# A change to a kernel

A Trainium2 kernel in raw Bass. Each change is traced through the code before it is run; then its result is given, and at the end why.

## The inputs

From the reference program:

~~~python
D_MODEL = 1024
BATCH = 1
SEQ = 512
DEPTH = 1
D_G = D_MODEL // 4
N_GROUPS = 5
D_MIX = N_GROUPS * D_G
N_SUB = 4
HEAD_DIM = D_G // N_SUB
CONV_A = 3
CONV_D = 31
CHUNK = 128
POOL_WINDOWS = (2, 4, 8, 16)
MEM_LEN = 256
LN_EPS = 1e-5
DEEPNORM_ALPHA = (2.0 * DEPTH) ** 0.25
DEEPNORM_BETA = (8.0 * DEPTH) ** -0.25
SPLIT_SIZES = (D_G, D_G, D_G, D_G, D_G, D_G, D_G, D_G, D_G, D_MIX)
D_IN = sum(SPLIT_SIZES)
SPLIT_OFFSETS = tuple(int(o) for o in np.cumsum(SPLIT_SIZES)[:-1])
DEPTH_2 = 2
N_MIXERS = 2
N_MLSTM = (DEPTH_2 + 1) // 2
N_HGRN = DEPTH_2 // 2
CHUNK_2 = 64
M_HEADS = 8
M_DV = D_MODEL // M_HEADS
M_DQK = M_DV // 2
M_QK = M_HEADS * M_DQK
M_V = M_HEADS * M_DV
M_PROJ = 2 * M_QK + 2 * M_V + 2 * M_HEADS
CONV_K = 4
IGATE_CAP = 15.0
HG_EXPAND = 128
HG_HEADS = D_MODEL // HG_EXPAND
HG_DK = HG_EXPAND
HG_DV = D_MODEL // HG_HEADS
HG_PROJ = 2 * HG_HEADS * HG_DK + 2 * D_MODEL
D_FF = 2816
N_EXPERTS = 8
TOP_K = 2
D_FF_EXPERT = D_FF // 2
EPS = 1e-6
NEG = -1e30
def setup_inputs(seed=0):
    out = dict(first_inputs(seed))
    for name, value in second_inputs(seed + 1).items():
        if name != "x":
            out[name + "_2"] = value
    return out
def setup_inputs(seed=0):
    import zlib
    import numpy as np
    out = dict(_drawn_inputs(seed))
    spreads = {}
    factors = {'mem': 3.363,
     'sg_ln_g': 8.0,
     'sg_ln_b': 8.0,
     'sg_b': 4.582,
     'pool_scale': 3.612,
     'cc_dw_b': 8.0,
     'cc_ln_g': 6.406,
     'cc_ln_b': 6.761,
     'w_kv': 3.581,
     'norm1_w_2': 5.624,
     'norm2_w_2': 3.582,
     'final_norm_w_2': 8.894,
     'm_i_bias_2': 8.0,
     'm_conv_b_2': 55.938,
     'm_norm_w_2': 8.0,
     'h_norm_w_2': 8.0}
    for name, (base, spread) in spreads.items():
        noise = np.random.default_rng([zlib.crc32(name.encode()), seed]).standard_normal(out[name].shape)
        drawn = base * np.exp(spread * noise) if base else spread * noise
        out[name] = __import__('jax').numpy.asarray(drawn.astype(out[name].dtype))
    for name, factor in factors.items():
        out[name] = (out[name] * factor).astype(out[name].dtype)
    return out
~~~

## The kernel

This version passes the check below. Parts that the changes do not touch are left out, as marked.

~~~python
import itertools
from contextlib import ExitStack
import concourse.bass as bass
from concourse import mybir
F32 = mybir.dt.float32
U32 = mybir.dt.uint32
ALU = mybir.AluOpType
ACT = mybir.ActivationFunctionType
AX = mybir.AxisListType.X
P = 128
S = 512
ST = S // P
D = 1024
KD = D // P
DG = 256
# ... lines 16 to 19 left out
FFE = FF // 2
KF = FF // P
KE = FFE // P
EXPERTS = 8
ALPHA = 2.0 ** 0.25
SLOTS = 8
SLOT = 11 * P
BANKS = 4
BIG = 1e30
COND = 1024
CHUNKS = 4
CAP = 192
CAPS = (CAP, 192, 160, 160, 144, 128, 128, 128)
FIRST = tuple(sum(CAPS[:r]) for r in range(EXPERTS))
GATHERS = -(-sum(CAPS) // P)
ROWS = GATHERS * P
# ... lines 36 to 54 left out
        self.sem, self.n = sem, 0
    def on(self, eng):
        def step(ins):
            self.n += 1
            ins.then_inc(self.sem, 1)
            eng.wait_ge(self.sem, self.n)
            return ins
        return step
class Stream:
    def __init__(self):
        self.uses, self.last, self.done = [0] * SLOTS, [0] * SLOTS, 0
# ... lines 66 to 68 left out
        plan.n, plan.kt, plan.dram, plan.base = n, kt, dram, base
        plan.done = self.done
# ... lines 71 to 83 left out
def rows(i, n):
    return slice(i * n, (i + 1) * n)
# ... lines 86 to 89 left out
        self.X = sb("x_res", [P, KD, S])
        self.HN = sb("x_norm", [P, KD, S])
        self.A = sb("act", [P, 32, S])
        self.W = sb("work", [P, 18, S])
        self.ring = sb("ring", [P, SLOTS, SLOT])
# ... lines 95 to 98 left out
        self.ones1024 = sb("ones1024", [P, P])
        self.ones = sb("ones", [P, P])
        self.lvl = sb("lvl", [P, 8, P], U32)
        self.more = sb("more", [P, 2, S])
# ... lines 103 to 127 left out
        self.ps = ctx.enter_context(nc.psum_tensor("banks", [P, 8, S], F32))
        self.loaded = [self.sem(f"slot{s}_loaded") for s in range(SLOTS)]
        self.blocks_done = self.sem("blocks_done")
        self.evac = self.sem("blocks_out")
        self.vlink, self.alink, self.glink = (Link(self.sem(n)) for n in ("dve_step", "act_step", "pool_step"))
# ... lines 133 to 140 left out
        self.stored = self.sem("stored")
        self.products, self.partials, self.combined, self.inputs, self.added = (self.sem("pair_" + n) for n in (
            "products", "partials", "weights_combined", "inputs_combined", "parts_added"))
# ... lines 144 to 151 left out
    def c(self, name):
        a, b = CCOL[name]
        return self.cst[:, a:b]
def load_first(m, sp, plan, last=SLOTS, first=0):
# ... lines 156 to 180 left out
    def one(b, s, use, block=block):
# ... lines 182 to 224 left out
        last = m.nc.tensor.matmul(out, lhs(k), rhs(k), start=(k == 0 and not onto), stop=(k == n - 1),
                                  skip_group_check=onto)
# ... lines 227 to 234 left out
def combine_inputs(m, eng, engine, act, sums, base, only=None):
# ... lines 236 to 238 left out
    if only in (None, S3):
        made(a11, a21, s3, ALU.subtract, S3)
    if only in (None, S1):
        made(a21, a22, s1, ALU.add, S1)
    if only in (None, S2):
        made(s1, a11, s2, ALU.subtract, S2)
    if only in (None, S4):
        made(a12, s2, s4, ALU.subtract, S4)
class Pairs:
    def __init__(self, m, plan, first, n, act, sums, banks, by_pool, tokens=(), sets=None):
        self.m, self.plan, self.first, self.n, self.act, self.sums, self.banks = m, plan, first, n, act, sums, banks
# ... lines 250 to 257 left out
        part = lambda q, i: m.ring[:, 4 * q + 2 * i:4 * q + 2 * i + 2, D + 2 * P:D + 3 * P]
# ... lines 259 to 389 left out
    def add(self, eng, j, which, to):
        m = self.m
        r1, r2, r3 = self.banks(j)
        a, b = to
        engine = m.nc.gpsimd if self.by_pool else m.nc.vector
        made = lambda out, x, y: give(eng, engine.tensor_tensor(self.halves(out), x, y, ALU.add), m.added,
                                      self.added_no(j, which))
        if which == C11:
            if self.by_pool:
                eng.wait_ge(m.partials, self.partial_no(j, self.OF_2))
                made(a[:, LO], self.halves(a[:, LO]), self.of_1)
            else:
                eng.wait_ge(m.products, self.product_no(j, P2))
                eng.wait_ge(m.partials, self.partial_no(j, self.OF_1))
                made(a[:, LO], self.halves(r3), self.of_1)
        elif which == C22:
            eng.wait_ge(m.partials, self.partial_no(j, self.OF_165))
            made(b[:, HI], self.halves(b[:, HI]), self.of_7)
        else:
            if self.by_pool:
                eng.wait_ge(m.partials, self.partial_no(j, self.OF_74))
                made(a[:, HI], self.halves(a[:, HI]), self.of_16)
            else:
                eng.wait_ge(m.products, self.product_no(j, P4))
                made(a[:, HI], self.halves(r2), self.of_16)
class Norm:
    def __init__(self, m, v, ones, sq, std, eps, centred, waits=True, bank=4):
# ... lines 417 to 420 left out
        self.v, self.ones, self.sq, self.std, self.eps, self.bank = v, ones, sq, std, eps, bank
# ... lines 422 to 429 left out
        bank, nt = m.ps[:, self.bank, :], self.n
# ... lines 431 to 436 left out
        bank = m.ps[:, self.bank + 1, :]
# ... lines 438 to 443 left out
    def square(self, m, act):
        if self.mean_k:
            act.wait_ge(m.norm_cent, self.mean_k)
        elif self.in_k:
            act.wait_ge(m.norm_in, self.in_k)
        m.nc.scalar.activation(self.sq, self.v, ACT.Square).then_inc(m.norm_sq, 1)
    def root(self, m, act, load=True):
        if load:
            m.nc.scalar.preload_act_table_set("natural_log_exp_and_others")
        act.wait_ge(m.norm_var, self.k)
        m.alink.on(act)(m.nc.scalar.activation(self.std, m.ps[:, self.bank + 1, :], ACT.Ln, bias=self.eps))
        m.nc.scalar.activation(self.std, self.std, ACT.Exp, scale=-0.5).then_inc(m.norm_std, 1)
# ... lines 456 to 463 left out
    def invert(self, m, dve):
        dve.wait_ge(m.norm_std, self.k)
    def spread(self, n=None):
        return self.std.unsqueeze(1).broadcast_to([P, n or self.n, S])
class TokenNorm:
    def __init__(self, m, layer, half, spread=True, sums=True):
        m.rms += sums
        m.rms_spreads += spread
        self.i, self.base, self.sums = m.rms, (m.rms - 1) * KD, (m.rms - 1) * (KD - 1)
        self.spread_n, self.scaled = m.rms_spreads, (m.rms_spreads - 1) * KD
        self.scale, self.shift = scale_of(m, layer, half), shift_of(m, layer, half)
        self.sq = m.W[:, 8:10, :]
        self.acc = m.W[:, 10, :]
        self.std, self.inv = m.small[:, 40:40 + ST], m.small[:, 44:44 + ST]
        self.bank = 6
    def square(self, m, act, k, x, bias=0.0):
        if k >= 2:
            act.wait_ge(m.rms_sum, self.sums + k - 1)
        m.nc.scalar.activation(self.acc if k == 0 else self.sq[:, k % 2, :], x, ACT.Square,
                               bias=bias).then_inc(m.rms_sq, 1)
    def add(self, m, pool, k):
        pool.wait_ge(m.rms_sq, self.base + k + 1)
        if k:
            pool.wait_ge(m.rms_sum, self.sums + k)
            m.nc.gpsimd.tensor_tensor(self.acc, self.acc, self.sq[:, k % 2, :], ALU.add).then_inc(m.rms_sum, 1)
        else:
            pool.sem_inc(m.rms_sum, 1)
    def stat(self, m, pe, parts):
        for n, (part, sem, count) in enumerate(parts):
            pe.wait_ge(sem, count)
            for t in range(ST):
                last = m.nc.tensor.matmul(m.ps[:, self.bank, t:t + 1], part[:, rows(t, P)], m.ones1024[:, 0:1],
                                          start=(n == 0 and t == 0), stop=(n == len(parts) - 1 and t == ST - 1))
        last.then_inc(m.rms_stat, 1)
# ... lines 498 to 500 left out
    def root(self, m, act):
        act.wait_ge(m.rms_stat, self.i)
        m.nc.scalar.activation(self.std, m.ps[:, self.bank, 0:ST], ACT.Sqrt, bias=m.c("eps6")).then_inc(m.rms_std, 1)
    def invert(self, m, dve):
        dve.wait_ge(m.rms_std, self.i)
        m.nc.vector.reciprocal(self.inv, self.std).then_inc(m.rms_inv, 1)
    def spread(self, m, pe):
        pe.wait_ge(m.rms_inv, self.i)
        for t in range(ST):
            last = m.nc.tensor.matmul(m.ps[:, 7, rows(t, P)], self.inv[:, t:t + 1].broadcast_to([P, P]), m.c("ident"),
                                      start=True, stop=True)
        last.then_inc(m.rms_spread, 1)
    def scale_tiles(self, m, dve):
        dve.wait_ge(m.rms_spread, self.spread_n)
        for k in range(KD):
            m.nc.vector.scalar_tensor_tensor(m.HN[:, k, :], m.X[:, k, :], self.scale(k), m.ps[:, 7, :], ALU.mult,
                                             ALU.mult).then_inc(m.rms_half, 1)
# ... lines 518 to 524 left out
def give(eng, ins, sem, count, by=1):
    ins.then_inc(sem, by)
    eng.wait_ge(sem, count)
DA, DGT, XC, XA, BA, CA, V, U, Q, GATE = 0, 2, 4, 6, 8, 10, 12, 14, 16, 18
YA, YB, YC, YD, YE = 0, 2, 4, 6, 8
# ... lines 530 to 534 left out
GROUPS, FIRST_GROUPS, EARLY_GROUPS, FIRST_CHUNKS, FFN_CHUNKS = 12 * D // COND, 3, 5, 4, 3
# ... lines 536 to 545 left out
        to = layer * 48 + half * 24 + 8
# ... lines 547 to 550 left out
        last = m.nc.tensor.matmul(m.ps[:, bank, c * 8 + j:c * 8 + j + 1], sums[:, rows(j, P)], m.ones[:, 0:1],
                                  start=True, stop=True)
    return last
def stage_first(m, a):
    nc, A, W, ps = m.nc, m.A, m.W, m.ps
# ... lines 556 to 560 left out
    sums = m.first_sums = wide(m.spare[:])
# ... lines 562 to 582 left out
    stat = lambda h, i: m.small[:, 16 * (h % 2) + 4 * i:16 * (h % 2) + 4 * i + 4]
# ... lines 584 to 741 left out
            def spread(c):
                pe.wait_ge(m.acc_ready, c + 1)
                spread_group(m, sums, 6, 0).then_inc(m.acc_done, 1)
# ... lines 745 to 926 left out
            def scale(j):
                for i in range(2):
                    h = 2 * j + i
                    dve.wait_ge(probs, h + 1)
                    step(nc.vector.reciprocal(ri(h), rs(h)))
                    give(dve, nc.vector.tensor_tensor(prob[i], prob[i],
                                                      ri(h).unsqueeze(2).broadcast_to([P, ST, MEM]), ALU.mult),
                         probs_scaled, h + 1)
# ... lines 935 to 1030 left out
    nc, X, W, A, ps = m.nc, m.X, m.W, m.A, m.ps
# ... lines 1032 to 1034 left out
    sums = [wide(A[:, 2 * i:2 * i + 2, :]) for i in range(CHUNKS, CHUNKS + EARLY_GROUPS - FIRST_GROUPS)]
# ... lines 1036 to 1038 left out
    sq, gsq = A[:, 12:14, :], A[:, 14:16, :]
    sq_sum, gsq_sum, xg_sum, xgb_sum, x_sum, total = (A[:, 16 + i, :] for i in range(6))
# ... lines 1041 to 1043 left out
    part, mean_g2, mean_gb, mean_b2 = cols[:, 32:35], cols[:, 36:37], cols[:, 37:38], cols[:, 38:39]
# ... lines 1045 to 1049 left out
    square, var, root, inv, shifted, first, cross, power = (small(i) for i in range(8))
    order = [2, 0, 3, 1, 4, 5, 6, 7]
    chunk_in, loaded_before = m.chunk_in, FIRST_GROUPS * KD // FIRST_CHUNKS
    summed, centred, squared, added, stat, spread_in, rooted, inverse, m.ln_rows, m.ln_biased = (
        m.sem("ln_" + n) for n in ("summed", "centred", "squared", "squares_added", "stat", "variance", "std", "inverse",
                                   "rows", "biased"))
# ... lines 1056 to 1135 left out
            def spread(bank, values):
                for t in range(ST):
                    last = nc.tensor.matmul(ps[:, bank, rows(t, P)], values[:, t:t + 1].broadcast_to([P, P]),
                                            m.c("ident"), start=True, stop=True)
                return last
# ... lines 1141 to 1274 left out
        last = m.nc.tensor.matmul(m.ps[:, b % BANKS, :], m.ring[:, s, rows(k, P)], act_in[:, k, :], start=(k == 0),
                                  stop=(k == kt - 1))
# ... lines 1277 to 1283 left out
def stage_m(m):
    nc, A, W, ps = m.nc, m.A, m.W, m.ps
# ... lines 1286 to 1308 left out
    with nc.Block() as block:
# ... lines 1310 to 1397 left out
        def _(act):
# ... lines 1399 to 1411 left out
            for k in range(KD):
# ... lines 1413 to 1417 left out
                nc.scalar.activation(m.HN[:, k, :], m.HN[:, k, :], ACT.Identity,
                                     bias=norm_in.shift(k)).then_inc(m.hn_ready, 1)
# ... lines 1420 to 1457 left out
        def _(pool):
# ... lines 1459 to 1467 left out
            def add_keys(h):
# ... lines 1469 to 1471 left out
                total, p = key_sum[:, h % 2, :], probs[h % 2]
# ... lines 1473 to 1576 left out
def stage_ffn(m):
    nc, A, W, X, HN, ps = m.nc, m.A, m.W, m.X, m.HN, m.ps
    up, down = m.plans["ffn_up"], m.plans["ffn_down"]
# ... lines 1580 to 1591 left out
    sums = [flat(A[:, 28 + 2 * i:30 + 2 * i, :]) for i in range(2)]
# ... lines 1593 to 1597 left out
    norm_out.sq, norm_out.acc = m.spare[:], work[:, 3 * a_dn:3 * a_dn + S]
    late, per = GROUPS - EARLY_GROUPS, 3
    pairs, outs = KF, KD // 2
    last = pairs - 1
# ... lines 1602 to 1611 left out
    bank = lambda j, i: ps[:, 3 * (j % 2) + i, 0:HALF]
    with nc.Block() as block:
# ... lines 1614 to 1769 left out
        def _(dve):
# ... lines 1771 to 1828 left out
            def add(d, half, value, done=0):
                x = X[:, d, half]
                made = nc.vector.scalar_tensor_tensor(x, value, gate(d), x, ALU.mult, ALU.add)
                if done:
                    give(dve, made, m.evac, down.done + done, 2)
                else:
                    step(made)
            for i in range(outs):
# ... lines 1837 to 1848 left out
                dve.wait_ge(m.blocks_done, down.done + 4 * i + 4)
# ... lines 1850 to 1862 left out
CROSS = [(0, 1), (2, 3), (1, 2), (1, 3), (0, 2), (0, 3)]
# ... lines 1864 to 1874 left out
def stage_h(m):
    nc, A, W, ps = m.nc, m.A, m.W, m.ps
# ... lines 1877 to 1881 left out
    lb_in, lb_exp, log_in, log_out, b_ready = (m.sem("h_" + n) for n in (
        "lb_in", "lb_exp", "log_in", "logs", "sums"))
    t_ready, e_ready, q_ready, k_ready, level_done, level_out, edge_in, cross_in, cross_done, cross_out, \
        head_done, head_out, scored, score_out, score_turned = (m.sem("hh_" + n) for n in (
# ... lines 1886 to 1893 left out
    late = lambda t, j: t.rearrange("p (n c) -> p n c", c=2 ** j)[:, :, 2 ** (j - 1):]
# ... lines 1895 to 1916 left out
    with nc.Block() as block:
# ... lines 1918 to 1923 left out
        def _(pe):
            by_feature = by_features(m, m.HN, KD)
            def project(kind, h):
# ... lines 1927 to 1932 left out
                make(ps[:, b % 2, :], m.ring[:, s, :]).then_inc(m.blocks_done, 1)
            def values(h):
# ... lines 1935 to 1939 left out
                for t in range(ST):
                    parts = [(t, atts[h % 2][:, t, :])] + [(s, cross[:, i, :]) for i, (s, tt) in enumerate(CROSS)
# ... lines 1942 to 1955 left out
            for h in range(HEADS):
                for j in range(LEVELS):
# ... lines 1958 to 1976 left out
                    width = P // 2 if j else P
# ... lines 1978 to 1999 left out
            for b in range(4, out.n):
                pe.wait_ge(m.evac, out.done + b - BANKS + 1)
# ... lines 2002 to 2019 left out
        def _(act):
            step = m.alink.on(act)
            def take(kind, h):
                act.wait_ge(m.blocks_done, out_of(kind, h))
# ... lines 2024 to 2029 left out
            def take_pair(j):
                (kind_a, h_a), (kind_b, h_b) = H_PAIRS[j]
                a, b = tiles(j)
                act.wait_ge(m.blocks_done, pairs.blocks_no(j))
                act.wait_ge(m.added, pairs.added_no(j, C21))
                if kind_b == "v":
                    nc.scalar.activation(b[:, LO], pairs.banks(j)[0], ACT.Copy).then_inc(m.evac, 2)
# ... lines 2037 to 2068 left out
            def edges(h):
                b = b_of(h)
                step(nc.scalar.activation(eq[:, P:], b[:, P:], ACT.Exp))
                for t in range(ST - 1):
                    last = nc.scalar.activation(ek[:, rows(t, P)], b[:, rows(t, P)], ACT.Exp, scale=-1.0,
                                                bias=b[:, (t + 1) * P - 1:(t + 1) * P])
# ... lines 2075 to 2184 left out
        def _(dve):
# ... lines 2186 to 2193 left out
            def sums(h):
# ... lines 2195 to 2226 left out
            def add(h, j):
                which = {P2: C11, P5: C22, P4: C21}
                for n, i in beside(h, j):
                    if i + 1 in which:
                        pairs.add(dve, n, which[i + 1], tiles(n))
# ... lines 2232 to 2285 left out
def stage_moe(m, a):
    nc, A, W, ps = m.nc, m.A, m.W, m.ps
    norm, final = m.norm_after["h_out"], m.norm_after["moe"]
    gate2 = gate_of(m, 1, 1)
# ... lines 2290 to 2293 left out
    logits, l2, eq, one1, one2, both, place = (tok(i) for i in range(7))
# ... lines 2295 to 2306 left out
    exp_in, exp_out, chosen, placed, first_slots, ids, tables, scattered, row_ready, row_out, row_stored, x0_made, \
        x0_out = (m.sem("r_" + n) for n in (
            "exp_in", "exp", "chosen", "ranks", "first_slots", "ids", "tables", "scattered", "row_turned", "row_out",
            "row_stored", "first_inputs", "first_inputs_out"))
    up, down = 2 * KE, KD
    total = up + down
    done = m.stream.done
    used = [len(range(s, total, SLOTS)) for s in range(SLOTS)]
    uses = list(m.stream.uses)
    per_pass = EXPERTS * total
# ... lines 2317 to 2320 left out
    order = m.sem("e_order")
# ... lines 2322 to 2327 left out
    hid = flat[:, KD * ROWS:KD * ROWS + KE * CAP].rearrange("p (k c) -> p k c", c=CAP)
    yT = flat[:, KD * ROWS + KE * CAP:KD * ROWS + (KE + KD) * CAP].rearrange("p (k c) -> p k c", c=CAP)
    rows_of = lambda r: out_rows[r % 2][0].rearrange("p a c -> p (a c)")
    silu_t = [W[:, 16 + i, 0:CAP] for i in range(2)]
    out_rows = [(m.HN[:, 4 * i:4 * i + 2, :], m.HN[:, 4 * i + 2:4 * i + 4, :]) for i in range(2)]
# ... lines 2333 to 2340 stand in the diff
    final.bank = again.bank = 4
# ... lines 2342 to 2347 stand in the diff
    early_at = over_at + 1 + EXPERTS
    late_at = early_at + 2 * ST
    added_early = lambda d: max(1, 2 * d)
    added_last = lambda d: min(2 * d + 3, 2 * KD)
    idx_in, turned, turned_out, silu, y_turned, y_copied = (
        m.sem("e_" + n) for n in ("rows_in", "turned", "turned_out", "silu", "y_turned", "y_copied"))
    y_stored = [m.sem(f"e_y_stored{i}") for i in range(2)]
    stored = [sum(16 * parts[q] for q in range(i, EXPERTS, 2)) for i in range(2)]
    unstored = [16 * (i == last_rank % 2) for i in range(2)]
    slots_in, slots_turned, slots_out, early_turned, last_mixed, added, mixed = (m.sem("e_" + n) for n in (
        "last_slots", "last_slots_turned", "last_slots_out", "early_turned", "last_mixed", "added", "early_mixed"))
    got_sem = [m.sem(f"e_gathered{i}") for i in range(BUFS)]
    def passes(eng, body, finish=None, between=(), late=None):
        body(0)
        if finish:
            finish()
        eng.wait_ge(tables, 1)
        n = eng.value_load(too_many, min_val=0, max_val=S)
        with eng.If(n > 0):
            for sem, count in between:
                eng.wait_ge(sem, count)
            if between:
                eng.sem_inc(order, 1)
            with eng.Fori(1, PASSES) as p:
                body(p)
            if late:
                late()
# ... lines 2375 to 2380 left out
    with nc.Block() as block:
        @block.gpsimd
        def _(pool):
# ... lines 2384 to 2392 left out
            def body(p):
                if not first_pass(p):
                    for i in range(2):
                        pool.wait_ge(y_stored[i], stored_by(i, p))
# ... lines 2397 to 2411 left out
                pool.wait_ge(tables, 2)
                for i in range(2):
# ... lines 2414 to 2420 stand in the diff
                    for j in range(2):
                        c = at + j * ST + t
# ... lines 2423 to 2425 left out
            def late():
                pool.wait_ge(turned, PASSES * GATHERS - 1)
                for i in range(2):
# ... lines 2429 to 2435 stand in the diff
            def body(p):
                with sp.Fori(0, EXPERTS) as r:
                    e = sp.value_load(m.table[0:1, bass.ds(r + (over_at + 1), 1)], min_val=0, max_val=EXPERTS - 1)
                    for b in range(total):
                        s = b % SLOTS
                        prev = b - SLOTS if b >= SLOTS else (used[s] - 1) * SLOTS + s - total
                        sp.wait_ge(m.blocks_done, p * per_pass + r * total + (done + prev + 1))
                        src = a["w_moe_up"][e * up + b] if b < up else a["w_moe_down"][e * down + (b - up)]
                        w = D if b < up else FFE
                        sp.dma_start(m.ring[:, s, 0:w], src).then_inc(m.loaded[s], 16)
            def store(norm):
                for k in range(KD):
                    sp.wait_ge(m.rms_half, norm.scaled + k + 1)
                    sp.dma_start(a["out"][:, k, :], m.HN[:, k, :]).then_inc(m.stored, 16)
            def late():
                store(again)
                sp.wait_ge(m.stored, 2 * 16 * KD)
            passes(sp, body, lambda: store(final), [(m.stored, 16 * KD)], late)
            sp.wait_ge(m.stored, 16 * KD)
        @block.tensor
        def _(pe):
# ... lines 2457 to 2466 left out
            nc.tensor.matmul(ps[:, 5, 0:(ST + 1) * EXPERTS], m.c("before"), both_of(ST + 1), start=True, stop=False)
# ... lines 2468 to 2482 left out
            def body(p):
# ... lines 2484 to 2492 left out
                def turn_result(r):
                    pe.wait_ge(m.evac, p * per_pass + (r * total + done + total))
# ... lines 2495 to 2503 stand in the diff
                    pe.wait_ge(y_copied, p * copies)
                    pe.sem_inc(order, 1)
                    for i in range(need[0]):
                        turn(i)
                for r in range(EXPERTS):
                    base, cap = r * total + done, CAPS[r]
# ... lines 2510 to 2514 left out
                    closing = first_pass(p) and r == last_rank
                    if closing:
                        turn_slots()
                    for b in range(total):
                        s = b % SLOTS
                        if b == 4 and 0 < r <= turned_ranks:
                            turn_result(r - 1)
                        if closing and b >= up:
# ... lines 2523 to 2529 stand in the diff
                            pe.wait_ge(m.evac, p * per_pass + (base + up))
                            pe.sem_inc(order, 1)
                        pe.wait_ge(m.loaded[s], p * (16 * used[s] * EXPERTS) + 16 * (uses[s] + r * used[s] + b // SLOTS + 1))
# ... lines 2533 to 2538 stand in the diff
                            w, act = m.ring[:, s, rows(k, P)], (xT[:, k, FIRST[r]:FIRST[r] + cap] if b < up else
                                                                hid[:, k, 0:cap])
                            if b >= up and r >= turned_ranks:
                                w, act = act, w
                            last = nc.tensor.matmul(ps[:, b % BANKS, 0:cap], w, act, start=(k == 0),
# ... lines 2544 to 2551 stand in the diff
                    last = nc.tensor.transpose(ps[:, 6, rows(t, P)], last_slots[:, rows(t, P)], m.c("ident"))
                last.then_inc(slots_turned, 1)
            def turn_early(d):
                if d >= 2:
                    pe.wait_ge(added, added_early(d - 2))
# ... lines 2557 to 2560 left out
            def mix_last(d):
                pe.wait_ge(slots_out, 1)
                if d >= 2:
                    pe.wait_ge(added, added_last(d - 2))
# ... lines 2565 to 2570 stand in the diff
                pe.wait_ge(turned_out, PASSES * GATHERS - 1)
                pe.wait_ge(mixed, 2 * ST)
                for k in range(KD):
# ... lines 2574 to 2586 stand in the diff
            for t in range(ST):
                act.wait_ge(row_ready, t + 1)
                give(act, nc.scalar.activation(x_rows[:, t, :].rearrange("p (a c) -> p a c", c=S),
                                               ps[:, 2 * (t % 2):2 * (t % 2) + 2, :], ACT.Copy,
                                               scale=norm.inv[:, t:t + 1]), row_out, t + 1)
                act.dma_start(m.d_rows[rows(t, P), :], x_rows[:, t, :]).then_inc(row_stored, 16)
            for k in range(KD):
                act.wait_ge(x0_made, k + 1)
                nc.scalar.activation(xT[:, k, 0:CAP], ps[:, x0_banks[k % len(x0_banks)], 0:CAP], ACT.Identity,
                                     bias=norm.shift(k), scale=norm.scale(k)).then_inc(x0_out, 1)
            act.wait_ge(exp_in, 1)
            give(act, nc.scalar.activation(w2, w2, ACT.Exp), exp_out, 1)
            def body(p):
                def take_turned(i):
                    act.wait_ge(turned, p * GATHERS + i)
                    pair = 4 + 2 * (i % 2)
                    for k in range(KD):
                        last = nc.scalar.activation(xT[:, k, rows(i, P)], ps[:, pair + k // 4, rows(k % 4, P)],
# ... lines 2605 to 2620 stand in the diff
                def result_rows(at, n):
                    return m.d_first[at:at + n, :] if first_pass(p) else m.d_result[bass.ds((p - 1) * ROWS + at, n), :]
                def store(r, main):
                    act.dma_start(result_rows(FIRST[r], P),
                                  main.rearrange("p a c -> p (a c)")).then_inc(y_stored[r % 2], 16)
# ... lines 2626 to 2628 left out
                for r in range(EXPERTS):
                    base, cap = r * total + done, CAPS[r]
                    closing = first_pass(p) and r == last_rank
                    for j in range(KE):
                        if j == 2 and 0 < r <= turned_ranks:
                            take_result(r - 1)
                        if j == 2 and closing:
                            act.wait_ge(slots_turned, 1)
                            nc.scalar.activation(slots_last, ps[:, 6, :], ACT.Copy).then_inc(slots_out, 1)
                        act.wait_ge(m.blocks_done, p * per_pass + (base + 2 * j + 1))
                        act.wait_ge(m.evac, p * per_pass + (base + max(2 * (j - 1), 0)))
                        nc.scalar.activation(silu_t[j % 2][:, 0:cap], ps[:, 2 * j % BANKS, 0:cap],
                                             ACT.Silu).then_inc(silu, 1)
# ... lines 2642 to 2663 stand in the diff
                    if r >= turned_ranks:
                        act.wait_ge(m.evac, p * per_pass + (base + total))
                        store(r, out_rows[r % 2][0])
                for i in range(2):
                    act.wait_ge(y_stored[i], p * stored[i] + (stored[i] - unstored[i]))
                act.sem_inc(order, 1)
# ... lines 2670 to 2682 stand in the diff
            def best(l, top, one):
                step(nc.vector.tensor_reduce(top, l, AX, ALU.max))
# ... lines 2685 to 2753 left out
            for t in range(ST):
                to = last_slots[:, rows(t, P)]
                step(nc.vector.tensor_scalar(to, m.slot_no[:, 0:P], moved[:, t:t + 1], w1[:, t:t + 1], ALU.is_equal,
# ... lines 2757 to 2759 left out
                last = nc.vector.tensor_tensor(to, to, other_slots, ALU.add)
# ... lines 2761 to 2770 left out
            def add(k, bank, count):
                give(dve, nc.vector.scalar_tensor_tensor(m.X[:, k, :], ps[:, bank, :], gate2(k), m.X[:, k, :],
                                                         ALU.mult, ALU.add), added, count)
            def add_early(d):
                dve.wait_ge(early_turned, d + 1)
                add(d, 4 + d % 2, added_early(d))
# ... lines 2777 to 2794 stand in the diff
                for r in range(EXPERTS):
                    base, cap = r * total + done, CAPS[r]
                    closing = first_pass(p) and r == last_rank
                    for j in range(KE):
                        dve.wait_ge(silu, p * (KE * EXPERTS) + (r * KE + j + 1))
                        dve.wait_ge(m.blocks_done, p * per_pass + (base + 2 * j + 2))
                        nc.vector.tensor_tensor(hid[:, j, 0:cap], silu_t[j % 2][:, 0:cap],
                                                ps[:, (2 * j + 1) % BANKS, 0:cap], ALU.mult).then_inc(m.evac, 2)
                        if closing and 4 <= j < 4 + ST:
                            mix(j - 4, 1)
                    if closing:
                        add_early(0)
# ... lines 2807 to 2816 stand in the diff
        m = Chip(nc, ctx)
        m.stream, m.cond_w = Stream(), a["cond_w"]
# ... lines 2819 to 2821 left out
        m.norm_after = {name: TokenNorm(m, *which) for name, which in (
            ("out", (0, 0, True, False)), ("m_out", (0, 1)), ("ffn_down", (1, 0)), ("h_out", (1, 1, False)),
            ("moe", (1, 1)), ("late", (1, 1)))}
# ... lines 2825 to 2835 left out
def lay_out(np, i):
# ... lines 2837 to 2867 left out
    m_in, up = i["m_w_in_2"][0], 2 * HEADS
# ... lines 2869 to 2880 left out
    down = i["ffn_w_down_2"][0].reshape(2, KE, P, KD, P).transpose(3, 0, 2, 1, 4)
# ... lines 2882 to 2898 left out
~~~

## The check

Each version is built for the chip and then run in the instruction-level simulator with its race detector on. The run must end, and the outputs must be finite and agree with the reference within bounds. A version can fail by a data race, a semaphore race, a deadlock, NaN or inf, wrong values, a read of memory that it has not written, or a refusal by the build. The simulator fills memory that was never written with NaN and refuses most reads of bytes that still belong to an earlier tile.

## Change 1, to the kernel above

~~~diff
--- before.py
+++ after.py
@@ -2333,8 +2333,18 @@
     need = [-(-(FIRST[r] + CAPS[r]) // P) for r in range(EXPERTS)]
     last_rank, blank = EXPERTS - 1, sum(CAPS)
     turned_ranks = sum(cap > P for cap in CAPS)
-    copies = 2 * turned_ranks
-    parts = [2 if cap > P else 1 for cap in CAPS]
+    tail_groups, tails = [], m.more[:].rearrange("p a c -> p (a c)").rearrange("p (k c) -> p k c", c=P)
+    for r in range(turned_ranks):
+        if not tail_groups or sum(CAPS[q] - P for q in tail_groups[-1] + [r]) > P:
+            tail_groups.append([])
+        tail_groups[-1].append(r)
+    group_of = {r: group for group in tail_groups for r in group}
+    tail_at = {r: sum(CAPS[q] - P for q in group if q < r) for r, group in group_of.items()}
+    closes_group = lambda r: group_of[r][-1] == r
+    copies_until = lambda r: r + 1 + sum(group[-1] <= r for group in tail_groups)
+    copies = copies_until(turned_ranks - 1)
+    parts = [1 + (len(group_of[r]) if r < turned_ranks and closes_group(r) else 0) for r in range(EXPERTS)]
+    pair_bank = lambda b: (up + (b - up) // 2) % BANKS
     after = KD * ROWS + KE * CAP
     again = m.norm_after["late"]
     final.scale = again.scale = lambda k: m.p("final", k)
@@ -2342,6 +2352,7 @@
     final.sq = again.sq = flat[:, after:after + 2 * S].rearrange("p (a c) -> p a c", c=S)
     final.acc = again.acc = flat[:, after + 2 * S:after + 3 * S]
     after += KD * CAP
+    inverse = final.sq[:, 0, :]
     last_slots, slots_last = flat[:, after:after + S], flat[:, after + S:after + 2 * S]
     other_slots = flat[:, after + 2 * S:after + 2 * S + P]
     of_choice, moved, in_range = m.small[:, 3 * ST:5 * ST], m.small[:, 48:48 + 2 * ST], m.small[:, 28:28 + 2 * ST]
@@ -2414,7 +2425,7 @@
                     pool.wait_ge(y_stored[i], stored[i] - unstored[i])
                 pool.sem_inc(order, 1)
                 gather(m.d_first, early_at)
-                for k in range(KD - 2):
+                for k in range(KD - 1):
                     final.add(m, pool, k)
             def gather(table, at):
                 for t in range(ST):
@@ -2429,7 +2440,7 @@
                     pool.wait_ge(y_stored[i], PASSES * stored[i] - unstored[i])
                 pool.sem_inc(order, 1)
                 gather(m.d_result, late_at)
-            passes(pool, body, between=[(added, 2 * KD)], late=late)
+            passes(pool, body, between=[(added, 2 * KD + 1)], late=late)
         @block.sync
         def _(sp):
             sp.wait_ge(ids, 1)
@@ -2495,9 +2506,9 @@
                     pe.wait_ge(turned_out, p * GATHERS + (need[min(r + 1, EXPERTS - 1)] - 1))
                     for k in range(KD):
                         last = nc.tensor.transpose(ps[:, 4 + k // 4, rows(k % 4, P)], yT[:, k, 0:P], m.c("ident"))
-                    tail = CAPS[r] - P
-                    for k in range(KD if tail else 0):
-                        last = nc.tensor.transpose(ps[0:tail, 6 + k // 4, rows(k % 4, P)], yT[:, k, P:CAPS[r]],
+                    width = tail_at[r] + CAPS[r] - P
+                    for k in range(KD if closes_group(r) else 0):
+                        last = nc.tensor.transpose(ps[0:width, 6 + k // 4, rows(k % 4, P)], tails[:, k, 0:width],
                                                    m.c("ident"))
                     last.then_inc(y_turned, 1)
                 if not first_pass(p):
@@ -2523,7 +2534,7 @@
                             turn_early(b - up)
                         if b == up:
                             if 0 < r <= turned_ranks:
-                                pe.wait_ge(y_copied, p * copies + 2 * r)
+                                pe.wait_ge(y_copied, p * copies + copies_until(r - 1))
                                 pe.sem_inc(order, 1)
                             for i in tiles_beside(p, r):
                                 turn(i)
@@ -2533,6 +2544,10 @@
                         prev = b - BANKS if b >= BANKS else max(range(b, total, BANKS)) - total
                         pe.wait_ge(m.evac, p * per_pass + (base + prev + 1))
                         kt = KD if b < up else KE
+                        if b >= up and r >= turned_ranks and not closing:
+                            if (b - up) % 2:
+                                rows_pair(p, r, b - 1)
+                            continue
                         for k in range(kt):
                             if closing and b > up and k == kt // 2:
                                 mix_last(b - up - 1)
@@ -2544,8 +2559,16 @@
                                                     stop=(k == kt - 1))
                         last.then_inc(m.blocks_done, 1)
                     if closing:
-                        mix_last(KD - 1)
+                        mix_half(0)
+                        mix_half(1)
                         return
+            def rows_pair(p, r, b):
+                s = b % SLOTS
+                for k in range(KE):
+                    last = nc.tensor.matmul(ps[:, pair_bank(b), 0:2 * P].rearrange("p (a c) -> p a c", c=P),
+                                            hid[:, k, 0:P], m.ring[:, s:s + 2, rows(k, P)], start=(k == 0),
+                                            stop=(k == KE - 1))
+                last.then_inc(m.blocks_done, 2)
             def turn_slots():
                 pe.wait_ge(slots_in, 1)
                 for t in range(ST):
@@ -2565,6 +2588,13 @@
                 pe.wait_ge(m.evac, last_rank * total + done + up + d + 1)
                 nc.tensor.matmul(ps[:, 6 + d % 2, :], rows_of(last_rank)[:, rows(d, P)], slots_last, start=True,
                                  stop=True).then_inc(last_mixed, 1)
+            def mix_half(i):
+                d = KD - 1
+                if i == 0:
+                    pe.wait_ge(added, added_last(d - 2))
+                    pe.wait_ge(m.evac, last_rank * total + done + total)
+                nc.tensor.matmul(ps[:, 6 + d % 2, rows(i, DG)], rows_of(last_rank)[:, rows(d, P)],
+                                 slots_last[:, rows(i, DG)], start=True, stop=True).then_inc(last_mixed, 1)
             def late():
                 pe.wait_ge(m.evac, PASSES * per_pass + done)
                 pe.wait_ge(y_copied, PASSES * copies)
@@ -2574,13 +2604,15 @@
                     for t in range(ST):
                         last = nc.tensor.transpose(ps[:, k, rows(t, P)], got[2 * t][:, rows(k, P)], m.c("ident"))
                 last.then_inc(early_turned, 1)
-                again.stat(m, pe, [(part, added, 3 * KD + 1) for part in (again.acc, again.sq[:, 0, :], again.sq[:, 1, :])])
+                again.stat(m, pe, [(part, added, 3 * KD + 2) for part in (again.acc, again.sq[:, 0, :], again.sq[:, 1, :])])
                 again.spread(m, pe)
             def finish():
-                final.stat(m, pe, [(final.acc, m.rms_sum, final.sums + KD - 2),
-                                   (final.sq[:, 0, :], m.rms_sq, final.base + KD - 1),
-                                   (final.sq[:, 1, :], m.rms_sq, final.base + KD)])
-                final.spread(m, pe)
+                pe.wait_ge(m.rms_sum, final.sums + KD - 1)
+                nc.tensor.matmul(ps[:, final.bank, :], m.ones1024[:], final.acc, start=True, stop=False)
+                for i, sem in ((0, m.rms_spread), (1, m.rms_stat)):
+                    pe.wait_ge(m.rms_sq, final.base + KD + i)
+                    nc.tensor.matmul(ps[:, final.bank, rows(i, DG)], m.ones1024[:],
+                                     final.sq[:, (KD - 1) % 2, rows(i, DG)], start=False, stop=True).then_inc(sem, 1)
             passes(pe, body, finish, [(m.rms_half, final.scaled + KD)], late)
         @block.scalar
         def _(act):
@@ -2605,16 +2637,19 @@
                                                     ACT.Identity, bias=norm.shift(k), scale=norm.scale(k))
                     last.then_inc(turned_out, 1)
                 def take_result(r):
-                    tail = CAPS[r] - P
+                    width = tail_at[r] + CAPS[r] - P
                     act.wait_ge(y_turned, p * turned_ranks + (r + 1))
                     rows_free(r)
                     main, rest = out_rows[r % 2]
                     nc.scalar.activation(main, ps[:, 4:6, :], ACT.Copy).then_inc(y_copied, 1)
-                    nc.scalar.activation(rest[0:tail], ps[0:tail, 6:8, :], ACT.Copy).then_inc(y_copied, 1)
-                    act.wait_ge(y_copied, p * copies + 2 * (r + 1))
+                    if closes_group(r):
+                        nc.scalar.activation(rest[0:width], ps[0:width, 6:8, :], ACT.Copy).then_inc(y_copied, 1)
+                    act.wait_ge(y_copied, p * copies + copies_until(r))
                     store(r, main)
-                    act.dma_start(result_rows(FIRST[r] + P, tail),
-                                  rest[0:tail].rearrange("p a c -> p (a c)")).then_inc(y_stored[r % 2], 16)
+                    for q in group_of[r] if closes_group(r) else ():
+                        tail = CAPS[q] - P
+                        act.dma_start(result_rows(FIRST[q] + P, tail), rest[tail_at[q]:tail_at[q] + tail].rearrange(
+                            "p a c -> p (a c)")).then_inc(y_stored[r % 2], 16)
                 def rows_free(r):
                     if not first_pass(p) or r >= 2:
                         act.wait_ge(y_stored[r % 2], stored_by(r % 2, p) + sum(16 * parts[q] for q in range(r % 2, r, 2)))
@@ -2642,22 +2677,31 @@
                     for i in tiles_beside(p, r):
                         take_turned(i)
                     if closing:
-                        nc.scalar.preload_act_table(ACT.Sqrt)
-                    for d in range(down):
+                        nc.scalar.preload_act_table_set("natural_log_exp_and_others")
+                    if r >= turned_ranks and not closing:
+                        rows_free(r)
+                        for b in range(up, total, 2):
+                            act.wait_ge(m.blocks_done, p * per_pass + (base + b + 2))
+                            nc.scalar.activation(rows_of(r)[:, rows((b - up) // 2, 2 * P)], ps[:, pair_bank(b), 0:2 * P],
+                                                 ACT.Copy).then_inc(m.evac, 2)
+                    for d in range(down - closing) if r < turned_ranks or closing else ():
                         b = up + d
+                        if closing and d:
+                            square(d - 1)
                         act.wait_ge(m.blocks_done, p * per_pass + (base + b + 1))
                         if r < turned_ranks:
-                            to = yT[:, d, 0:cap]
+                            to = yT[:, d, 0:P]
+                            nc.scalar.activation(tails[:, d, tail_at[r]:tail_at[r] + cap - P], ps[:, b % BANKS, P:cap],
+                                                 ACT.Copy)
                         else:
                             to = rows_of(r)[:, rows(d, P)]
                             if d == 0:
                                 rows_free(r)
-                        nc.scalar.activation(to, ps[:, b % BANKS, 0:cap], ACT.Copy).then_inc(m.evac, 1)
-                        if closing and d >= 2:
-                            square(d - 2)
+                        nc.scalar.activation(to, ps[:, b % BANKS, 0:P], ACT.Copy).then_inc(m.evac, 1)
                     if closing:
                         square(KD - 2)
-                        square(KD - 1)
+                        for i in range(2):
+                            square_half(i)
                         for i in range(2):
                             act.wait_ge(y_stored[i], stored[i] - unstored[i])
                         return
@@ -2670,13 +2714,27 @@
             def square(k):
                 act.wait_ge(added, added_last(k))
                 final.square(m, act, k, m.X[:, k, :])
+            def square_half(i):
+                act.wait_ge(added, added_last(KD - 1) + i)
+                if i == 0:
+                    act.wait_ge(m.rms_sum, final.sums + KD - 2)
+                nc.scalar.activation(final.sq[:, (KD - 1) % 2, rows(i, DG)], m.X[:, KD - 1, rows(i, DG)],
+                                     ACT.Square).then_inc(m.rms_sq, 1)
+            def inverse_root():
+                for i, sem, n in ((0, m.rms_spread, final.spread_n), (1, m.rms_stat, final.i)):
+                    act.wait_ge(sem, n)
+                    m.alink.on(act)(nc.scalar.activation(inverse[:, rows(i, DG)], ps[:, final.bank, rows(i, DG)],
+                                                         ACT.Ln, bias=m.c("eps6")))
+                for i, sem in ((0, m.rms_inv), (1, m.rms_std)):
+                    nc.scalar.activation(inverse[:, rows(i, DG)], inverse[:, rows(i, DG)], ACT.Exp,
+                                         scale=-0.5).then_inc(sem, 1)
             def late():
-                act.wait_ge(added, 3 * KD)
+                act.wait_ge(added, 3 * KD + 1)
                 nc.scalar.activation(flat[:, 0:KD * S], m.X[:].rearrange("p a c -> p (a c)"),
                                      ACT.Square).then_inc(m.rms_sq, 1)
                 again.root(m, act)
-            passes(act, body, lambda: final.root(m, act),
-                   [(added, 2 * KD), (m.rms_sum, final.sums + KD - 2), (m.stored, 16 * KD)], late)
+            passes(act, body, inverse_root,
+                   [(added, 2 * KD + 1), (m.rms_sum, final.sums + KD - 1), (m.stored, 16 * KD)], late)
         @block.vector
         def _(dve):
             step = m.vlink.on(dve)
@@ -2777,18 +2835,23 @@
             def add_last(d):
                 dve.wait_ge(last_mixed, d + 1)
                 add(d, 6 + d % 2, added_last(d))
+            def add_half(i):
+                d = KD - 1
+                dve.wait_ge(last_mixed, d + 1 + i)
+                nc.vector.scalar_tensor_tensor(m.X[:, d, rows(i, DG)], ps[:, 6 + d % 2, rows(i, DG)], gate2(d),
+                                               m.X[:, d, rows(i, DG)], ALU.mult, ALU.add).then_inc(added, 1)
             def late():
                 for t in range(ST):
                     mix(t, 2)
                 dve.wait_ge(early_turned, KD + 1)
                 for k in range(KD):
-                    add(k, k, 2 * KD + k + 1)
+                    add(k, k, 2 * KD + k + 2)
                 squares = flat[:, 0:KD * S].rearrange("p (a c) -> p a c", c=S)
-                dve.wait_ge(m.rms_sq, final.base + KD + 1)
+                dve.wait_ge(m.rms_sq, final.base + KD + 2)
                 step(nc.vector.tensor_tensor(final.acc, squares[:, 0, :], squares[:, 1, :], ALU.add))
                 for k in range(2, KD - 2):
                     step(nc.vector.tensor_tensor(final.acc, final.acc, squares[:, k, :], ALU.add))
-                give(dve, nc.vector.tensor_copy(final.sq, squares[:, KD - 2:KD, :]), added, 3 * KD + 1)
+                give(dve, nc.vector.tensor_copy(final.sq, squares[:, KD - 2:KD, :]), added, 3 * KD + 2)
                 again.invert(m, dve)
                 again.scale_tiles(m, dve)
             def body(p):
@@ -2807,10 +2870,17 @@
                         for d in range(1, KD):
                             add_early(d)
                             add_last(d - 1)
-                        add_last(KD - 1)
+                        dve.wait_ge(m.blocks_done, base + total)
+                        nc.vector.tensor_copy(rows_of(r)[:, rows(KD - 1, P)],
+                                              ps[:, (total - 1) % BANKS, 0:P]).then_inc(m.evac, 1)
+                        add_half(0)
+                        add_half(1)
             def finish():
-                final.invert(m, dve)
-                final.scale_tiles(m, dve)
+                dve.wait_ge(m.rms_inv, final.i)
+                dve.wait_ge(m.rms_std, final.i)
+                for k in range(KD):
+                    nc.vector.scalar_tensor_tensor(m.HN[:, k, :], m.X[:, k, :], final.scale(k), inverse, ALU.mult,
+                                                   ALU.mult).then_inc(m.rms_half, 1)
             passes(dve, body, finish, late=late)
 def program(nc, a):
     with ExitStack() as ctx:
~~~

### Trace

1. The hunks in order.
- Setup: `tail_groups`, `tail_at`, `tails` over `m.more`, `copies`, `parts`, `pair_bank`, `inverse` over `final.sq[:, 0, :]`.
- Pool: one more `final.add`; `added` target 2*KD + 1.
- PE: grouped tail transposes in banks 6 and 7, `y_copied` targets, `rows_pair`, `mix_half` in bank 7, new `finish` in bank 4.
- ACT: `take_result`, paired evacuation, table set, squares moved up one trip, `square_half`, `inverse_root`.
- DVE: `add_half`, last block copy, `late` counts, new `finish`.

2. Tail groups. `CAPS` gives tails 64, 64, 32, 32, 16 and `turned_ranks` 5. Groups are [0, 1] (128 rows) and [2, 3, 4] (80). `tail_at` is 0, 64, 0, 32, 64. `tails` is 8 by 128 columns, exactly `m.more`'s 1024. The widths transposed are 128 at r=1 and 80 at r=4, all written. Any other users of `m.more` in this stage would be in the lines left out.

3. Is `tails` overwritten while still read? Rank 2 writes columns 0:32 after its `take_result(1)`, which waits `y_turned` for the transposes of rank 1. The write-before-read side is also covered: the yT copy carrying `evac` follows the `tails` copy on ScalarE's FIFO, and `turn_result` waits for the whole rank's `evac`.

4. Store counts. `copies_until` is 1, 3, 4, 5, 7. `take_result` increments once for the main rows and once more at ranks 1 and 4, hence 7 in all. `parts` is 1, 3, 1, 1, 4, 1, 1, 1; DMAs at rank 1 are 1 + 2, at rank 4 are 1 + 3. `rows_free` sums the same `parts`, so both buffers are protected.

5. `rows_pair`, with up=22 and total=30. Pairs start at 22, 24, 26, 28 in slots 6-7, 0-1, 2-3, 4-5 and banks 2, 3, 0, 1. Both loads are waited for before each odd b. Bank 3 at b=25 needs evac base+22, past block 19. Bank 0 at b=27 needs base+24; bank 1 at b=29 needs base+26. The next rank's b=0 asks base−1, so the jump by two leaves all four pairs drained. The output is tokens by 256 columns, and ACT copies it to `rows((b - up) // 2, 2 * P)`. Shapes and counts agree.

6. Closing rank: can DVE's `evac` increment stand in for ACT's? `mix_last(6)` needs up+7, ACT's seven copies. DVE's copy comes after `add_last(6)`, which waits `last_mixed` 7, hence after `mix_last(6)`. The order is therefore fixed.

7. Does moving `square(d - 1)` ahead of the block wait form a cycle? At d=1, ACT needs `added` 3: `add_early(1)`, then `add_last(0)`. PE supplies `turn_early(1)` at block up+1 and `mix_last(0)` halfway through it, using ACT's d=0 copy. At d=6 the same holds for `mix_last(5)`. Pool's adds need only ranks below 7 stored. No cycle appears.

8. Counts at the tail. `added` reaches 15 at `add_last(6)`, then 16 and 17 at the halves; `square_half` waits 16 and 17. `rms_sq` gets 7 + 2 = 9, and `late` adds the tenth, matching KD + 2. `rms_sum` gets 7, matching KD − 1. `late` adds end at 25 = 3*KD + 1, then the copy makes 26. The four norm semaphores each still rise once.

9. `inverse` reuses `sq[:, 0, :]`. Pool's k=6 add read it, and PE waits `rms_sum` KD − 1 before the products that release ACT. The second square buffer, k=7, waits KD − 2, Pool's k=5 add. HN writes in `finish` follow ACT's `y_stored` waits, and Ln links precede the in-place Exp. Values are x·scale·exp(−½ ln(mean + eps)), mathematically the same as before.

10. `mix_half`, bank 6 + 7 % 2 = 7 for both halves. PE waits only `if i == 0`, then issues i=1 straight after i=0. Half 0 raises `last_mixed` to 8. `add_half(0)` waits `d + 1 + i` = 8 and reads `ps[:, 7, 0:256]`; half 1 may then be writing `ps[:, 7, 256:512]`, on the same 128 partitions. Does anything hold one for the other? `add_half(0)` does not wait for 9, and `mix_half(1)` waits for no `added`. Nothing orders them. The Trainium skill's PSUM page says a TensorE write and a VectorE read of one bank and quadrant collide even on disjoint columns, and that the hardware neither arbitrates nor stalls.

11. Timing: DVE is released when half 0 completes and PE already has half 1 queued, so the overlap is the expected course. This is the purpose of the split.

12. The new `finish` repeats it in bank 4. The half-0 product raises `rms_spread`; ACT then reads columns 0:256 for Ln while the half-1 product writes 256:512, which no wait holds back for that read. By the bits alone the accumulation works: the full-width `start=True` sets the bits, and both halves add. How the builder treats two `stop=True` halves of one group is not printed.

13. In `mix_half`, the second `start=True` clears the bank's bits but not half 0's data, so values survive it.

14. Weighing: byte ranges, counts and values all trace clean. Two pairs of accesses, first `add_half(0)` against `mix_half(1)` in bank 7, then Ln against the second `finish` product in bank 4, share a bank with no order. A PSUM bank conflict is the likeliest failure, met first in bank 7. It would pass only if the detector compares bytes rather than banks.

Verdict before the run: it fails with a data race (chance of passing: 42 in 100).

### Result

The version failed with a data race.

~~~text
PsumBankConflict: PSUM bank conflict (core 0): DVE READ(banks) and the earlier PE WRITE(banks) both use PSUM bank 7, partitions 0-31, and nothing orders them: the earlier instruction is PE instruction #5510 and engine DVE is only synchronized with PE instructions through #5509.
Prior Instruction I-14651 :  PE Matmult out=[dt.float32@banks_set+3840:[[4096, 128], [1, 256]]] in=[dt.float32@sb_act_set+14656:[[16384, 128], [1, 256]], dt.float32@sb_x_norm_set+2944:[[4096, 128], [1, 128]]] start_tensor_calc=True stop_tensor_calc=True tile_size=(128, 128) tile_position=(0, 0)  update:S[e_last_mixed]++1
Current Instruction I-20306 : DVE TensorScalarPtr wait:S[e_last_mixed]>=8 out=[dt.float32@sb_x_res_set+3584:[[4096, 128], [1, 256]]] in=[dt.float32@banks_set+3584:[[4096, 128], [1, 256]], dt.float32@sb_mod_set+95:[[96, 128], [1, 1]], dt.float32@sb_x_res_set+3584:[[4096, 128], [1, 256]]] op0=AluOpType.mult reverse0=False op1=AluOpType.add reverse1=False apply_transpose=False is_tensor_scalar_addr=False is_scalar_tensor_tensor=True is_tensor_tensor_scan=False negate_second_output=False  update:S[e_added]++1
~~~

## Trying a fix

Step 10 found it: PE #5510 is half 1, writing `banks_set+3840`; DVE, released by `e_last_mixed>=8`, reads +3584, both in bank 7. Each half needs its own bank: 6 and 7. Step 12's twin needs the same, banks 4 and 5.

~~~diff
--- before.py
+++ after.py
@@ -2592,7 +2592,7 @@
                 d = KD - 1
                 if i == 0:
-                    pe.wait_ge(added, added_last(d - 2))
+                    pe.wait_ge(added, added_last(d - 1))
                     pe.wait_ge(m.evac, last_rank * total + done + total)
-                nc.tensor.matmul(ps[:, 6 + d % 2, rows(i, DG)], rows_of(last_rank)[:, rows(d, P)],
+                nc.tensor.matmul(ps[:, 6 + i, rows(i, DG)], rows_of(last_rank)[:, rows(d, P)],
                                  slots_last[:, rows(i, DG)], start=True, stop=True).then_inc(last_mixed, 1)
             def late():
@@ -2609,8 +2609,10 @@
             def finish():
                 pe.wait_ge(m.rms_sum, final.sums + KD - 1)
-                nc.tensor.matmul(ps[:, final.bank, :], m.ones1024[:], final.acc, start=True, stop=False)
+                for i in range(2):
+                    nc.tensor.matmul(ps[:, final.bank + i, rows(i, DG)], m.ones1024[:], final.acc[:, rows(i, DG)],
+                                     start=True, stop=False)
                 for i, sem in ((0, m.rms_spread), (1, m.rms_stat)):
                     pe.wait_ge(m.rms_sq, final.base + KD + i)
-                    nc.tensor.matmul(ps[:, final.bank, rows(i, DG)], m.ones1024[:],
+                    nc.tensor.matmul(ps[:, final.bank + i, rows(i, DG)], m.ones1024[:],
                                      final.sq[:, (KD - 1) % 2, rows(i, DG)], start=False, stop=True).then_inc(sem, 1)
             passes(pe, body, finish, [(m.rms_half, final.scaled + KD)], late)
@@ -2724,5 +2726,5 @@
                 for i, sem, n in ((0, m.rms_spread, final.spread_n), (1, m.rms_stat, final.i)):
                     act.wait_ge(sem, n)
-                    m.alink.on(act)(nc.scalar.activation(inverse[:, rows(i, DG)], ps[:, final.bank, rows(i, DG)],
+                    m.alink.on(act)(nc.scalar.activation(inverse[:, rows(i, DG)], ps[:, final.bank + i, rows(i, DG)],
                                                          ACT.Ln, bias=m.c("eps6")))
                 for i, sem in ((0, m.rms_inv), (1, m.rms_std)):
@@ -2839,5 +2841,5 @@
                 d = KD - 1
                 dve.wait_ge(last_mixed, d + 1 + i)
-                nc.vector.scalar_tensor_tensor(m.X[:, d, rows(i, DG)], ps[:, 6 + d % 2, rows(i, DG)], gate2(d),
+                nc.vector.scalar_tensor_tensor(m.X[:, d, rows(i, DG)], ps[:, 6 + i, rows(i, DG)], gate2(d),
                                                m.X[:, d, rows(i, DG)], ALU.mult, ALU.add).then_inc(added, 1)
             def late():
~~~

The halves no longer share a bank with the other engine's access. Bank 6 is free once `added` reaches 15, now waited for before half 0, and that wait also puts `add_early(7)`'s read of bank 5, count 14, before `finish`. No semaphore count changes, and each variance half has its own `start` and `stop`. The remaining risk is a later fault in the new tail, such as an unordered use of `inverse` or a left-out user of these banks. Chance of passing: 83 in 100.

The patched version passed the check.

The run confirms that the race is gone and that nothing it hid shows in the simulator; the patched version was not run on a chip. Both overlaps stay possible, now in separate banks. Each half's matmul and its own reader still share a bank, and the reader waits for that matmul. The new target adds no order, since the `evac` wait already follows `add_last(6)`. "No semaphore count changes" holds for increments only: one `added` target goes from 13 to 15. The bank 4 hunks were not tested alone. The full-width accumulator product becomes two matmuls.

## Why change 1 failed

The rule that decides it is in the message and on the Trainium skill's PSUM page: accesses of two engines conflict by bank and 32-partition quadrant, not by bytes. Before the change, one full-width `mix_last(KD - 1)` was followed by `add_last(KD - 1)`, which waited for that matmul.

On a chip the run would be spoiled whenever the accesses overlap: the page reports `PSUM_COLLISION` and mostly wrong data for the reader, even on disjoint columns.

The trace in hindsight. Step 10 decided it, and the run bears it out. The doubt in step 14 about a detector that "compares bytes" is settled: it goes by bank and partitions.

Step 12's second conflict, in bank 4, was not reached in the failing run. The patched version removes it by giving each half its own start matmul and bank, so step 12's doubt about two `stop=True` halves of one group stays open.

Step 11's overlap as "the expected course" is a timing guess. Step 2 left other users of `m.more` open because lines of the stage are left out; the patched version keeps the same `tails`, and no fault was reported there.

To carry over. When one PSUM matmul is split into column halves so that another engine can start on the first half, check that the second half goes to another bank or waits for that reader; disjoint columns of one bank and quadrant still conflict.
